# A change to a kernel

A Trainium2 kernel in raw Bass. Each change is traced through the code before it is run; then its result is given, and at the end why.

## The inputs

From the reference program:

~~~python
D_MODEL = 1024
BATCH = 1
SEQ = 128
DEPTH = 2
DEC_BATCH = 1
DEC_SEQ = 512
PAST_LEN = 128
GRID_W = 64
H_A = 4
D_A = 64
H_B = 4
D_B = 128
CONV_K = 5
CHUNK = 64
H_C = 4
D_C = 128
WIN_R = 8
WIN_C = 16
N_EXPERTS = 16
D_EXPERT = 1024
EC_FACTOR = 2
Q_BLOCK = 128
ROPE_BASE = 10000.0
EPS = 1e-6
NEG = -1e30
W_A = H_A * 2 * D_A
W_B = H_B * D_B
W_C = H_C * D_C
SPLIT_SIZES = (W_A, W_A, W_A,
               W_B, W_B, W_B, W_B,
               2 * H_B, 2 * H_B,
               W_C, W_C, W_C,
               D_MODEL, D_MODEL, D_MODEL)
D_IN = 3 * W_A + 4 * W_B + 4 * H_B + 3 * W_C + 3 * D_MODEL
kernel_name = 'hybrid_diffusion_prefix_trunk_step'
_drawn_inputs = setup_inputs
def setup_inputs(seed: int = 0) -> dict:
    key = jax.random.key(seed)
    keys = iter(jax.random.split(key, 40))
    def nrm(shape, scale):
        return jax.random.normal(next(keys), shape, jnp.float32) * scale
    D = D_MODEL
    dt = jnp.exp(jax.random.uniform(next(keys), (DEPTH, 2, H_B), jnp.float32, math.log(1e-3), math.log(1e-1)))
    return {
        'x_prompt': nrm((BATCH, SEQ, D), 1.0),
        'x_sample': nrm((DEC_BATCH, DEC_SEQ, D), 1.0),
        'c': nrm((DEC_BATCH, D), 1.0),
        'cache_diff_k': nrm((DEC_BATCH, DEPTH, PAST_LEN, H_A, 2 * D_A), 1.0),
        'cache_diff_v': nrm((DEC_BATCH, DEPTH, PAST_LEN, H_A, 2 * D_A), 1.0),
        'cache_na_k': nrm((DEC_BATCH, DEPTH, PAST_LEN, H_C, D_C), 1.0),
        'cache_na_v': nrm((DEC_BATCH, DEPTH, PAST_LEN, H_C, D_C), 1.0),
        'state_delta': nrm((DEC_BATCH, DEPTH, 2, H_B, D_B, D_B), 0.1),
        'c_ctx': nrm((D,), 1.0),
        'w_ada': nrm((DEPTH, D, 6 * D), 0.5 * D ** -0.5),
        'b_ada': nrm((DEPTH, 6 * D), 0.02),
        'g_norm1': 1.0 + nrm((DEPTH, D), 0.02),
        'g_norm2': 1.0 + nrm((DEPTH, D), 0.02),
        'w_in': nrm((DEPTH, D, D_IN), D ** -0.5),
        'conv_w': nrm((DEPTH, CONV_K, 3 * W_B), CONV_K ** -0.5),
        'a_log': jnp.log(jax.random.uniform(next(keys), (DEPTH, 2, H_B), jnp.float32, 1.0, 16.0)),
        'dt_bias': jnp.log(jnp.expm1(dt)),
        'g_onorm': 1.0 + nrm((DEPTH, D_B), 0.02),
        'lam_qk': nrm((DEPTH, 4, D_A), 0.1),
        'g_subln': 1.0 + nrm((DEPTH, 2 * D_A), 0.02),
        'rpb': nrm((DEPTH, H_C, 2 * WIN_R - 1, 2 * WIN_C - 1), 0.1),
        'w_br_a': nrm((DEPTH, W_A, D), W_A ** -0.5),
        'w_br_b': nrm((DEPTH, W_B, D), W_B ** -0.5),
        'w_br_c': nrm((DEPTH, W_C, D), W_C ** -0.5),
        'w_out': nrm((DEPTH, D, D), D ** -0.5),
        'w_router': nrm((DEPTH, D, N_EXPERTS), D ** -0.5),
        'w_e_gate': nrm((DEPTH, N_EXPERTS, D, D_EXPERT), D ** -0.5),
        'w_e_up': nrm((DEPTH, N_EXPERTS, D, D_EXPERT), D ** -0.5),
        'w_e_down': nrm((DEPTH, N_EXPERTS, D_EXPERT, D), D_EXPERT ** -0.5),
        'g_final': 1.0 + nrm((D,), 0.02),
    }
def setup_inputs(seed=0):
    import zlib
    import numpy as np
    out = dict(_drawn_inputs(seed))
    spreads = {}
    factors = {'cache_na_k': 3.719,
     'cache_na_v': 3.182,
     'state_delta': 3.342,
     'g_norm2': 6.615,
     'g_onorm': 8.0,
     'g_subln': 8.0,
     'rpb': 64.0,
     'g_final': 8.555}
    for name, (base, spread) in spreads.items():
        noise = np.random.default_rng([zlib.crc32(name.encode()), seed]).standard_normal(out[name].shape)
        drawn = base * np.exp(spread * noise) if base else spread * noise
        out[name] = __import__('jax').numpy.asarray(drawn.astype(out[name].dtype))
    for name, factor in factors.items():
        out[name] = (out[name] * factor).astype(out[name].dtype)
    return out
~~~

## The kernel

This version passes the check below. Parts that the changes do not touch are left out, as marked.

~~~python
import math
from contextlib import ExitStack
import numpy as np
import concourse.bass as bass
from concourse import mybir
F32 = mybir.dt.float32
U32 = mybir.dt.uint32
ALU = mybir.AluOpType
ACT = mybir.ActivationFunctionType
AX = mybir.AxisListType.X
P = 128
D = 1024
KD = D // P
DEPTH = 2
TS, TP = 512, 128
T = TS + TP
NT = T // P
NTS = TS // P
H = 4
BR = H * P
NE, DE = 16, 1024
SLS = 2 * TS // NE
SLP = 2 * TP // NE
SL = SLS + SLP
# ... lines 25 to 31 left out
EPS = 1e-6
# ... lines 33 to 62 left out
for _c, (_n, _i) in enumerate(PLAN):
# ... lines 64 to 75 left out
MOE_AT = {_m: _q for _q, _m in enumerate(MOE)}
NMOE = len(MOE)
MOE_DONE = {_m: _q + 1 + sum(_part == "d1" for _, _part in MOE[:_q + 1]) for _q, _m in enumerate(MOE)}
NDONE = NMOE + NE
LAYER_CHUNKS = PRE_CHUNKS + NMOE
FIRST_UNITS = 0
NROWS = 3
# ... lines 83 to 89 stand in the diff
assert PRE_CHUNKS % RING == 0 and NMOE % MRING == 0
def slot_of(c):
    l, q = c // LAYER_CHUNKS, c % LAYER_CHUNKS
    if q < PRE_CHUNKS:
        return q % RING, l * (PRE_CHUNKS // RING + NMOE // MRING) + q // RING + 1
    s, n = MSLOTS[(q - PRE_CHUNKS) % MRING], (q - PRE_CHUNKS) // MRING + 1
# ... lines 96 to 136 left out
def constants():
    c = np.zeros((P, CSTW + D + T), np.float32)
# ... lines 139 to 163 left out
    put("eps", np.full((P, 1), EPS))
    c[:, CSTW + D:] = np.arange(T)
# ... lines 166 to 170 left out
GAPS |= {(_i, _j): _q for _i in range(5) for _j, _q in enumerate(STEPS)}
# ... lines 172 to 182 left out
def drains():
    at, left, out = iter(fill_units()), 0, {}
    unit = next(at)
    left = unit[3]
    for gap, n in GAPS.items():
        out[gap] = []
        for _ in range(n):
# ... lines 190 to 192 left out
            if left == 0:
                out[gap].append(unit[:3])
                unit = next(at, None)
                left = unit[3] if unit else 0
# ... lines 197 to 204 left out
    out, at = {}, 0
# ... lines 206 to 253 left out
    def link(self, ins):
        self.mark(ins)
        self.wait()
def build(nc, A, O):
    with ExitStack() as ctx:
        sig = Signals(nc, ctx)
# ... lines 260 to 262 left out
        hT = sb("hT", KD * T)[:, :].rearrange("p (k t) -> p k t", k=KD)
# ... lines 264 to 284 left out
        def at(off, shape):
            n = int(np.prod(shape))
            v = arena[:, off:off + n]
            if len(shape) == 2:
                v = v.rearrange("p (a b) -> p a b", a=shape[0])
            if len(shape) == 3:
                v = v.rearrange("p (a b c) -> p a b c", a=shape[0], b=shape[1])
            return v
# ... lines 293 to 299 left out
        NS = 23880
        sqb, rt = at(NS, (2, T)), at(NS + 2 * T, (2, T))
# ... lines 302 to 312 left out
        for a, bufs in enumerate((GB, gL, gE)):
# ... lines 314 to 340 left out
        XE = [at(20992 + KD * (SLS + SLOTP) * i, (KD, SLS + SLOTP)) for i in range(2)]
        picked = [at(22528 + D * i, (D,)) for i in range(NROWS)]
        h2tok = at(15872, (NT, D))
# ... lines 344 to 347 left out
        best, slot = at(25760, (SL + 16,)), at(25856, (SL + 16,))
        gsam, gpro = at(25952, (NE,)), at(25968, (NE,))
        hid, hidp = at(12288, (512,)), at(12800, (256,))
        hidT, hidTp = at(13056, (4, 2, SLS)), at(13568, (2, 4, SLOTP))
        Y = [at(D * i, (D,)) for i in range(NROWS)]
        ysum = [at(3072 + D * t + 1024 * (t == NTS), (D,)) for t in range(NT)]
        iota, onehot = at(9856, (T,)), at(9216, (T,))
# ... lines 355 to 361 stand in the diff
        W = [work[:, 512 * i:512 * i + 512] for i in range(6)]
        SCORED = [(work[:, 1536 * i:1536 * i + T], work[:, 1536 * i + 2 * TS - TP:1536 * i + 3 * TS]) for i in range(2)]
        MAIN, CTX = (slice(0, TS), slice(TP, T)), (slice(TS, T), slice(0, TP))
        RPW = WINK + COLS
        scr = nc.dram_tensor("rpb_scratch", [DEPTH, H * (2 * WIN_R - 1), COLS * RPW], F32).ap()
        spill = nc.dram_tensor("spill", [DEPTH, len(SPILLED) + len(LATE), P, H * T], F32).ap()
        h2rows = [nc.dram_tensor(f"h2_rows{l}", [T, D], F32).ap() for l in range(DEPTH)]
        moesum = [nc.dram_tensor(f"moe_sum{l}", [T, D], F32).ap() for l in range(DEPTH)]
        gscr = nc.dram_tensor("decay_sums", [DEPTH, 2 * NT * H * P], F32).ap()
        nscr = nc.dram_tensor("delta_lower", [DEPTH, 2 * NT, 2, P, H * P], F32).ap()
        xspill = nc.dram_tensor("x_spill", [DEPTH, P, KD * T], F32).ap()
# ... lines 373 to 375 left out
        def tile_t(t):
            return slice(t * P, (t + 1) * P)
# ... lines 378 to 388 left out
        def last_banks(t):
            return ((W[0], W[1]), (W[3], W[4]), (W[2], W[5]))[t % 3]
# ... lines 391 to 404 left out
        lamc = sc[:, 188:189]
        lam4 = sc[:, 189:193]
        mx, nm, rs, cf = [[stat[:, 16 * i + a:16 * i + b] for i in range(2)] for a, b in ((0, 4), (4, 6), (6, 10), (10, 12))]
        mxp, nmp, rsp, cfp = [stat[:, 32 + 8 * i:40 + 8 * i] for i in range(4)]
        orms = sc[:, 220:240]
        sof = sc[:, 240:245]
# ... lines 411 to 417 stand in the diff
            def slot_free(c):
                l, q = c // LAYER_CHUNKS, c % LAYER_CHUNKS
                s = slot_of(c)[0]
                if q < PRE_CHUNKS + MRING and s == 3:
                    sp.wait_ge(sig["unit_computed"], unit_no(l, "wo"))
                elif q < PRE_CHUNKS + MRING and s == 4:
# ... lines 424 to 435 left out
            for l in range(DEPTH):
                def load_plan(q):
                    name, i = PLAN[q]
                    c = chunk_no(l, name, i)
                    if name == "ada":
                        if l and i == 1:
                            sp.wait_ge(sig["scattered"], 16 * SUMS * l)
# ... lines 443 to 489 left out
                sp.dma_start(xspill[l], xflat).then_inc(sig["x_moved"], 16)
# ... lines 491 to 504 left out
                sp.dma_start(O["new_diff_v"][0, l].rearrange("t h d -> t (h d)"), aV[:, NTS, :])\
# ... lines 506 to 538 left out
                for g in range(2, 6):
# ... lines 540 to 544 left out
                    if g == 2:
                        sp.dma_start(xflat, xspill[l]).then_inc(sig["x_moved"], 16)
# ... lines 547 to 551 left out
            for t in range(NT):
                sp.wait_ge(sig["y_ready"], t + 1)
                sp.dma_start(O["y_sample"][0, tile_t(t), :] if t < NTS else O["y_prompt"][0], ysum[t])\
                    .then_inc(sig["x_moved"], 16)
            sp.wait_ge(sig["x_moved"], 16 * (2 * DEPTH + NT))
        @block.gpsimd
        def _(pool):
# ... lines 559 to 561 left out
            for l in range(DEPTH):
# ... lines 563 to 577 left out
                if l:
                    pool.wait_ge(sig["x_added"], l * XADDS)
# ... lines 580 to 618 left out
                pool.wait_ge(sig["rows_cleared"], (1 + NROWS) * l + 1)
# ... lines 620 to 639 left out
                for i, (kk, vv) in enumerate((("cache_diff_k", "cache_diff_v"), ("cache_na_k", "cache_na_v"))):
# ... lines 641 to 645 left out
                def load_bias(h):
# ... lines 647 to 651 left out
                    for r in range(GROWS):
                        off = ((l * H + h) * (2 * WIN_R - 1) + WIN_R - 1 - r) * row + COLS - 1
                        pool.dma_start(bmt[h % 2][COLS * r:COLS * r + COLS, 0, :].rearrange("p (r x) -> p r x", r=GROWS),
                                       bass.AP(scr.tensor, off, [[RPW - 1, COLS], [row, GROWS], [1, WINK]]))\
                            .then_inc(sig[f"bias{h % 2}_loaded"], 16)
                def mask_bias(h):
                    b = bmt[h % 2]
                    raw = b[:, 0, :].rearrange("p (b a x) -> p a b x", b=NTS, a=2)
                    pool.wait_ge(sig[f"bias{h % 2}_loaded"], 16 * GROWS * (l * H // 2 + h // 2 + 1))
# ... lines 661 to 664 left out
                    for kind in range(3):
                        for half in range(2):
# ... lines 667 to 669 left out
                            if kind == 2 * half:
                                for s in range(2):
                                    x = slice(COLS // 2 * (1 - s), COLS // 2 * (2 - s))
                                    pool.tensor_tensor(out[:, 64 * s:64 * s + 64].rearrange("p (a b c) -> p a b c", a=2, b=NTS),
                                                       rel[:, :, :, x], mask[:, x].unsqueeze(1).unsqueeze(1)
                                                       .to_broadcast([P, 2, NTS, COLS // 2]),
                                                       ALU.add).then_inc(sig["bias_ready"], 1)
                            else:
                                pool.tensor_tensor(out.rearrange("p (a b c) -> p a b c", a=2, b=NTS), rel,
                                                   mask.unsqueeze(1).unsqueeze(1).to_broadcast([P, 2, NTS, COLS]), ALU.add)\
# ... lines 680 to 687 left out
                for b in range(NROWS):
                    pool.memset(picked[b][SLS:SLS + SLOTP, :], 0.0).then_inc(sig["rows_cleared"], 1)
                    pool.wait_ge(sig["rows_cleared"], (1 + NROWS) * l + b + 2)
                pool.wait_ge(sig["x_moved"], 16 * (2 * l + 2))
                for half in range(2):
# ... lines 693 to 696 left out
                    pool.tensor_tensor(x, x, xtmpp[:, half], ALU.add).then_inc(sig["prompt_added"], 1)
# ... lines 698 to 700 left out
                pool.indirect_dma_start(picked[0][0:SLS, :], None, h2rows[l][0:TS, :],
                                        bass.IndirectOffsetOnAxis(token[0:SLS, 0:1], 0))\
                    .then_inc(sig["rows0_loaded"], 16)
                pool.wait_ge(sig["rows0_loaded"], 16 * (l * len(range(0, NE + NROWS, NROWS)) + 1))
                pool.wait_ge(sig["prompt_rows_moved"], 32 * (l + 1))
                pool.wait_ge(sig["slots_ready"], 5 * l + 4)
                for e in range(NE + 1):
                    if e < NE:
                        if e >= NROWS:
                            pool.wait_ge(sig["rows_turned"], (NE + 1) * l + e - NROWS + 2)
                        rows, index = (slice(0, SL), token[:, e:e + 1]) if e else (slice(SLS, SL), first_prompt)
                        pool.indirect_dma_start(picked[e % NROWS][rows, :], None, h2rows[l],
                                                bass.IndirectOffsetOnAxis(index, 0))\
                            .then_inc(sig[f"rows{e % NROWS}_loaded"], 16)
                    if e == NROWS and l + 1 == DEPTH:
                        pool.wait_ge(sig["logits_rowed"], 2 * DEPTH)
                        pool.dma_start(frow, A["g_final"].partition_broadcast(P)).then_inc(sig["vectors_loaded"], 16)
                    if e >= 2:
                        s = e - 2
                        pool.wait_ge(sig["left_copied"], l * NE + s + 1)
                        pool.wait_ge(sig["right_copied"], l * NE + s + 1)
                        if s == 0:
                            pool.wait_ge(sig["sum_begun"], 16 * NT * (l + 1))
                        if l or s:
                            pool.wait_ge(sig["scattered"], 16 * (l * SUMS + s))
                        pool.indirect_dma_start(moesum[l], bass.IndirectOffsetOnAxis(token[:, s:s + 1], 0),
                                                Y[s % NROWS][0:SL, :], None, compute_op=ALU.add)\
                            .then_inc(sig["scattered"], 16)
# ... lines 729 to 734 stand in the diff
            tr = nc.tensor.transpose
            unit = [0]
            def begin(n):
                if n >= 2:
                    pe.wait_ge(sig["unit_emptied"], n - 1)
# ... lines 740 to 746 left out
            def project(l, name, i, src, kk=KD, wait=None, after=None):
                c = chunk_no(l, name, i)
                w = chunk_in(c)
                bank = begin(unit_no(l, name, i))
                for m in range(4):
                    for k in range(kk):
                        if wait and m == 0:
                            pe.wait_ge(*wait(k))
                        last = mm(bank[:, tile_t(m)], w[:, k, m * P:(m + 1) * P], src[:, k, TS:T],
# ... lines 756 to 759 left out
                for m in range(4):
                    bank = begin(unit_no(l, name, i, 1 + m))
                    for k in range(kk):
                        if wait and m == 0:
                            pe.wait_ge(*wait(KD + k))
                        last = mm(bank[:, :], w[:, k, m * P:(m + 1) * P], src[:, k, 0:TS],
# ... lines 766 to 791 left out
            def fill_rows(l, name, i):
                w = chunk_in(chunk_no(l, name, i))
                bank = begin(unit_no(l, name, i))
                for m in range(4):
                    for k in range(KD):
                        last = mm(bank[:, tile_t(m)], w[:, k, m * P:(m + 1) * P], hT[:, k, TS:T],
# ... lines 798 to 802 left out
                for m in range(4):
                    bank = begin(unit_no(l, name, i, 1 + m))
                    for k in range(KD):
                        last = mm(bank[:, :], w[:, k, m * P:(m + 1) * P], hT[:, k, 0:TS],
# ... lines 807 to 810 left out
            def fill_tokens(l, name, i):
                w = chunk_in(chunk_no(l, name, i))
                for t in range(NT):
                    big = begin(unit_no(l, name, i, t))
                    for k in range(KD):
                        last = mm(big[:, :], hT[:, k, tile_t(t)], w[:, k, :], start=k == 0, stop=k == KD - 1)
# ... lines 817 to 819 left out
            def late_units(l, i):
                for j in range(5):
# ... lines 822 to 825 left out
                    for s in range(KD):
                        if j == 0:
                            for k in range(4 * (s % 2), 4 * (s % 2) + 4):
                                m = s // 2
                                last = mm(ps[1][:, tile_t(m)], w[:, k, m * P:(m + 1) * P], hT[:, k, TS:T],
                                          start=k == 0, stop=k == KD - 1)
                        else:
                            last = mm(ps[1][:, :], w[:, s, (j - 1) * P:j * P], hT[:, s, 0:TS],
# ... lines 834 to 872 left out
            for l in range(DEPTH):
# ... lines 874 to 905 left out
                for i, s in enumerate(("qb", "kb", "vb", "zb")):
# ... lines 907 to 911 left out
                    project(l, s, 0, hT, wait=(lambda k: (sig["h_ready"], 2 * l * KD + k + 1)) if i == 0 else None,
# ... lines 913 to 1004 left out
                def branch(br):
# ... lines 1006 to 1054 left out
                    def weigh(h):
# ... lines 1056 to 1065 left out
                        else:
                            pe.wait_ge(sig["probs_copied"], NA * nb + 1 + NTS * (h + 1))
                            pe.wait_ge(sig["ctx_copied"], H * nb + h + 1)
                            bank = weighed(h)
# ... lines 1070 to 1119 left out
                def sub_sums():
                    for h in range(H):
                        pe.wait_ge(sig["tile_squared"], (H + 2) * l + h + 1)
# ... lines 1123 to 1137 left out
                for u in range(KD):
# ... lines 1139 to 1141 left out
                    bank = begin(wo_unit(l, half, m))
# ... lines 1143 to 1148 left out
                    if u == 4:
                        pe.wait_ge(sig["mod2_ready"], 2 * l + 2)
                        mm(W[0][:, 96:96 + 2 * NE], ones[:, :], wsum.rearrange("p g e -> p (g e)"), start=True, stop=True)
                        pe.wait_ge(sig["x_added"], XADDS * l + 4)
                        router_rows(0, W[2], slice(0, TS), 0)
                def wo_prompt(half, m):
                    bank = begin(wo_unit(l, half, None))
# ... lines 1156 to 1173 left out
                pe.wait_ge(sig["x_added"], XADDS * l + 8)
# ... lines 1175 to 1195 left out
                for half in range(2):
# ... lines 1197 to 1200 left out
                    pe.wait_ge(sig["tile_squared"], (H + 2) * l + H + half + 1)
# ... lines 1202 to 1218 left out
                tr(W[3][0:SLS, P:P + NE], slot[0:NE, 0:SLS], ident[0:NE, 0:NE]).then_inc(sig["slot_turned"], 1)
# ... lines 1220 to 1240 left out
                def turn_rows(e):
                    b = e % NROWS
                    pe.wait_ge(sig[f"rows{b}_loaded"], 16 * (l * len(range(b, NE, NROWS)) + e // NROWS + 1 + (b == 0) * (l + 1)))
# ... lines 1244 to 1247 left out
                def expert_chunk(e, part, runs=None):
                    n = moe_no(l, e, part)
                    w = chunk_in(l * LAYER_CHUNKS + PRE_CHUNKS + MOE_AT[e, part])\
                        .rearrange("p a b -> p (a b)").rearrange("p (k n) -> p k n", n=D)
                    kind, half = part[0], int(part[1])
                    big, low = dict(g=(ps[0], W[3]), u=(ps[1], W[4]), d=(W[2], W[5]))[kind]
                    if half == 0 and l * NE + e and (not runs or runs[0]):
# ... lines 1255 to 1258 left out
                        else:
                            pe.wait_ge(sig["left_copied"], l * NE + e)
                            pe.wait_ge(sig["right_copied"], l * NE + e)
# ... lines 1262 to 1270 left out
                    for wide in runs or ((True, False) if half == 0 else (False, True)):
                        for kk in range(4):
                            k = 4 * half + kk
                            x = hidT[:, kk, half, :] if kind == "d" else XE[e % 2][:, k, 0:SLS]
                            xp = hidTp[:, k % 2, k // 2, :] if kind == "d" else XE[e % 2][:, k, SLS:SLS + SLOTP]
# ... lines 1276 to 1296 left out
                pe.wait_ge(sig["rows0_loaded"], 16 * (l * len(range(0, NE + NROWS, NROWS)) + 1))
                turn_first(slice(0, SLS)).then_inc(sig["rows_turned"], 1)
# ... lines 1299 to 1302 left out
                pe.wait_ge(sig["rows0_loaded"], 16 * (l * len(range(0, NE + NROWS, NROWS)) + 2))
                turn_first(slice(SLS, SLS + SLOTP)).then_inc(sig["rows_turned"], 1)
# ... lines 1305 to 1323 left out
                final = Y[(NE - 1) % NROWS][0:SL, :]
                if l + 1 == DEPTH:
                    break
                modulate(l + 1, 0)
                pe.wait_ge(sig["left_copied"], NE * (l + 1))
                pe.wait_ge(sig["right_copied"], NE * (l + 1))
                pe.wait_ge(sig["scattered"], 16 * SUMS * (l + 1))
                for half in range(2):
                    for k in range(4):
                        mm(W[3 + half][:, tile_t(k)], ysum[NTS][:, tile_t(4 * half + k)], ident, start=True, stop=False)
                        last = mm(W[3 + half][:, tile_t(k)], final[:, tile_t(4 * half + k)], onehot[0:SL, TS:T],
                                  start=False, stop=True)
                    last.then_inc(sig["sum_turned"], 1)
                for k in range(KD):
                    if k >= 1:
                        pe.wait_ge(sig["x_added"], XADDS * (l + 1) - KD + k - 1)
                    mm(W[2 + 2 * (k % 2)][:, :], final[:, tile_t(k)], onehot[0:SL, 0:TS], start=True, stop=False)
                    for t in range(NTS):
                        last = mm(W[2 + 2 * (k % 2)][:, tile_t(t)], ysum[t][:, tile_t(k)], ident,
                                  start=False, stop=t == NTS - 1)
                    last.then_inc(sig["sum_turned"], 1)
                    if k in (1, 3, 5):
                        modulate(l + 1, (k + 1) // 2)
# ... lines 1347 to 1363 stand in the diff
            ch = Chain(act, sig["act_chain"])
            eps = C("eps")
            for half in range(2):
                act.dma_start(xT[:, 4 * half:4 * half + 4, :], A["x"][:, 4 * half:4 * half + 4, :])\
                    .then_inc(sig[f"x{half}_loaded"], 16)
            def unit(n):
# ... lines 1370 to 1375 left out
            def copy_unit(n, dst, f=ACT.Copy, scale=1.0):
                emptied(a_(dst, unit(n)[:, :], f, scale=scale))
# ... lines 1378 to 1385 left out
            def square(n, k, words=T):
                if k >= 2:
                    act.wait_ge(sig["square_added"], SQADDS * n + max(1, k - 2))
                a_(sqb[:, k % 2, 0:words], xT[:, k, 0:words], ACT.Square).then_inc(sig["squared"], 1)
            def root(n):
                act.wait_ge(sig["square_summed"], n + 1)
                act.wait_ge(sig["consts_loaded"], 16)
                a_(rt[:, 0, TS:T], W[1][:, 0:TP], ACT.Sqrt, bias=eps, scale=1.0 / D).then_inc(sig["rooted"], 1)
                a_(rt[:, 0, 0:TS], W[0][:, :], ACT.Sqrt, bias=eps, scale=1.0 / D).then_inc(sig["rooted"], 1)
            def norm(l):
                for k in range(KD):
                    act.wait_ge(sig["x_added"], XADDS * l - KD + k + 1)
# ... lines 1398 to 1402 left out
            def shift(n, base):
                for i, (g, cols) in enumerate(GRP[::-1]):
                    for k in range(KD):
                        act.wait_ge(sig["h_scaled"], (2 * n + i) * KD + k + 1)
                        a_(hT[:, k, cols], hT[:, k, cols], ACT.Identity, bias=mod[:, base + k, g:g + 1])\
# ... lines 1408 to 1420 left out
            for l in range(DEPTH):
                shift(l, 0)
                def drain(gap):
                    for name, i, j in DRAINS[gap]:
# ... lines 1425 to 1427 left out
                        if name == "ada":
                            if i % 4 == 3:
                                act.wait_ge(sig["x_moved"], 16 * (2 * l + 1))
# ... lines 1431 to 1433 left out
                        if n < NSTAGE:
                            act.wait_ge(sig["x_moved"], 16 * (2 * l + 1))
# ... lines 1436 to 1442 left out
                        else:
                            copy_unit(unit_no(l, name, i, j), stage[n % NSTAGE], scale=0.125 if name == "qa" else 1.0)
# ... lines 1445 to 1449 left out
                for i, s in enumerate(("qb", "kb", "vb")):
# ... lines 1451 to 1463 left out
                def keep_keys(t):
# ... lines 1465 to 1469 left out
                    for h in range(H):
                        last = a_(W[0][:, tile_t(h)], W[0][:, tile_t(h)], ACT.Square,
                                  accum_out=ssk[:, H * t + h:H * t + h + 1])
# ... lines 1473 to 1478 left out
                a_(gt2, gt2, ACT.Ln, bias=1.0).then_inc(sig["rates_ready"], 1)
# ... lines 1480 to 1492 left out
                a_(rk, rk, ACT.Sqrt).then_inc(sig["decays_ready"], 1)
# ... lines 1494 to 1527 left out
                a_(orms, orms, ACT.Sqrt).then_inc(sig["layer_rooted"], 1)
# ... lines 1529 to 1552 left out
                for br in range(2):
                    nb = 2 * l + br
                    def exps(i):
# ... lines 1556 to 1561 left out
                        if h < 0:
                            for g in range(H):
                                for c in range(2 - br):
                                    j = 2 * g + c
                                    last = a_(prob[p][:, c, tile_t(g)], s[2 * c][:, tile_t(g)], ACT.Exp,
                                              bias=nmp[:, j:j + 1], scale=1.0 if br == 0 else P ** -0.5,
                                              accum_out=rsp[:, j:j + 1])
                        elif br == 0:
                            for c in range(2):
                                last = a_(prob[p][:, c, :], SCORED[p][c], ACT.Exp, bias=nm[p][:, c:c + 1],
                                          accum_out=rs[p][:, c:c + 1])
# ... lines 1573 to 1630 left out
                for h in range(H):
                    a_(sq1[:, h, :], oaT[:, h, :], ACT.Square).then_inc(sig["tile_squared"], 1)
                for b, s in enumerate(BRANCHES):
                    for half in range(2):
# ... lines 1635 to 1640 left out
                        for m in range(4):
# ... lines 1642 to 1644 left out
                            if g == 1 and m == 1:
                                act.wait_ge(sig["sub_summed"], l + 1)
                                for h in range(H):
                                    a_(rt1[:, h, 0:TS], W[h][:, :], ACT.Sqrt, bias=eps, scale=1.0 / P)
                                a_(rt1[:, :, TS:T], h4(W[4]), ACT.Sqrt, bias=eps, scale=1.0 / P)\
# ... lines 1650 to 1653 left out
                switch_to(ACT.Sqrt)
                for u in range(KD):
                    emptied(a_(xtmp[:, u % 2, :], unit(wo_unit(l, u // 4, u % 4))[:, :], ACT.Copy,
                               scale=mod[:, 16 + u, 0:1]))
                    act.wait_ge(sig["x_added"], XADDS * l + u + 1)
                    square(2 * l + 1, u, TS)
                def route(i, tiles, cols, bank, sums):
                    act.wait_ge(sig["logits_rowed"], 2 * l + i + 1)
                    a_(affT[:, cols], bank[:, 0:cols.stop - cols.start], ACT.Copy).then_inc(sig["logits_copied"], 1)
                    act.wait_ge(sig["tokens_summed"], 2 * l + i + 1)
                    a_(rstd[:, tiles], sums[:, 0:tiles.stop - tiles.start], ACT.Sqrt, bias=eps, scale=1.0 / D)\
                        .then_inc(sig["tokens_rooted"], 1)
# ... lines 1666 to 1668 left out
                def gate_prompt(half):
                    bank = unit(wo_unit(l, half, None))
                    for k in range(4):
                        last = a_(xtmpp[:, half, k, :], bank[:, tile_t(k)], ACT.Copy, scale=mod[:, 16 + 4 * half + k, 1:2])
                    emptied(last)
                def keep_h(first, last_):
                    for n in range(first, last_):
                        t, half = n // 2, n % 2
                        act.wait_ge(sig["x_turned"], 4 * NT * l + n + 1)
                        a_(h2tok[:, t, 512 * half:512 * half + 512], W[4 + half][:, :], ACT.Copy, scale=rstd[:, t:t + 1])\
# ... lines 1679 to 1683 left out
                def keep_x(first, last_):
# ... lines 1685 to 1690 left out
                    for t in range(NT):
                        act.dma_start(moesum[l][tile_t(t), :], xrow[:, t, :]).then_inc(sig["sum_begun"], 16)
# ... lines 1693 to 1699 left out
                a_(sqp[:, 0:4, :], xT[:, 0:4, TS:T], ACT.Square).then_inc(sig["tile_squared"], 1)
                switch_to(ACT.Sqrt)
# ... lines 1702 to 1704 left out
                a_(sqp[:, 4:8, :], xT[:, 4:8, TS:T], ACT.Square).then_inc(sig["tile_squared"], 1)
# ... lines 1706 to 1708 left out
                act.dma_start(iota[0:SL, :], A["consts"][0:SL, CSTW + D:CSTW + D + T]).then_inc(sig["prompt_rows_moved"], 16)
# ... lines 1710 to 1723 left out
                    a_(hidTp, W[1][:, 0:256].rearrange("p (m q s) -> p m q s", m=2, q=4), ACT.Copy)\
                        .then_inc(sig["hidT_ready"], 1)
                for e in range(NE + 1):
                    if e:
                        copy_turned(e - 1)
                    if e < NE:
# ... lines 1730 to 1740 stand in the diff
            act.wait_ge(sig["scratch_moved"], 48 * DEPTH)
        @block.vector
        def _(dve):
            v_ = nc.vector
            ch = Chain(dve, sig["vec_chain"])
            TT, TSC, STT = v_.tensor_tensor, v_.tensor_scalar, v_.scalar_tensor_tensor
# ... lines 1747 to 1750 left out
            def norm_root(n, g):
                dve.wait_ge(sig["rooted"], 2 * n + 2 - g)
                cols = GRP[g][1]
                ch.link(v_.reciprocal(rt[:, 0, cols], rt[:, 0, cols]))
            def add_square(n, k, words=T):
                if 1 <= k < KD - 1:
# ... lines 1757 to 1760 left out
                    TT(total, total if k > 1 else sqb[:, 0, 0:words], sqb[:, k % 2, 0:words], ALU.add)\
                        .then_inc(sig["square_added"], 1)
            def norm_scale(g, col):
                cols = GRP[g][1]
                for k in range(KD):
                    STT(hT[:, k, cols], xT[:, k, cols], col(k, g), rt[:, 0, cols], ALU.mult, ALU.mult)\
# ... lines 1767 to 1776 left out
            for l in range(DEPTH):
# ... lines 1778 to 1786 left out
                ch.link(TT(mod[:, 0:16, :], mod[:, 0:16, :],
                           vcol[:, 0:16].unsqueeze(2).to_broadcast([P, 16, 2]), ALU.add))
                ch.link(STT(amod[:, 0], mod[:, 8:16, :], 1.0, vcol[:, V_G1:V_G1 + 8].unsqueeze(2).to_broadcast([P, KD, 2]),
                            ALU.add, ALU.mult))
# ... lines 1791 to 1803 left out
                for i, s in enumerate(("qb", "kb", "vb")):
                    for h in range(H):
# ... lines 1806 to 1811 left out
                        ch.link(TSC(dst, src[:, 0:T + 4], taps[0], None, ALU.mult))
                        for j in range(1, CONV):
                            last = STT(dst, src[:, j:j + T + 4], taps[j], dst, ALU.mult, ALU.add)
# ... lines 1815 to 1822 left out
                ch.link(TT(by_tile(gt1), ab[:, :, 0:8].rearrange("p t (d h) -> p t d h", d=2),
                           dtb.unsqueeze(1).to_broadcast([P, NT, 8]).rearrange("p t (d h) -> p t d h", d=2), ALU.add))
                STT(gt2, gt1, -1.0, gt1, ALU.mult, ALU.max).then_inc(sig["dt_abs"], 1)
                dve.wait_ge(sig["rates_ready"], 2 * l + 2)
                ch.mark(TSC(beta, beta, 1.0, None, ALU.add))
                ch.link(STT(gt1, gt1, 0.0, gt2, ALU.max, ALU.add))
                for d in range(2):
                    g, x = [y[:, 20 * d:20 * d + 20].rearrange("p (t h) -> p t h", t=NT) for y in (gg, gt1)]
                    last = STT(g, x, -1.0, nega[:, 4 * d:4 * d + 4].unsqueeze(1).to_broadcast([P, NT, H]), ALU.mult, ALU.mult)
                last.then_inc(sig["g_ready"], 1)
                ch.mark(v_.reciprocal(beta, beta))
# ... lines 1834 to 1908 left out
                def rotate(hook):
                    for (name, j), part in ROTATIONS[hook]:
# ... lines 1911 to 1921 left out
                        else:
                            TT(x, x, rot, ALU.add).then_inc(sig["rotated"], 1)
                for p in range(NG // 2):
# ... lines 1925 to 1964 left out
                    for a, (d, t, st) in enumerate(two):
                        ch.link(TT(gO[a], gO[a], h4(W[2 + a]), ALU.add))
                        ot = otok[:, t, :].rearrange("p (h c) -> p h c", h=H)
                        if ADDS[2 * p + a]:
                            dve.wait_ge(sig["o_added"], 2 * n + a)
                            TT(ot, ot, gO[a], ALU.add).then_inc(sig["o_added"], 1)
# ... lines 1971 to 1975 left out
                STT(orms, orms, 1.0 / P, ssq, ALU.mult, ALU.add).then_inc(sig["token_sums"], 1)
# ... lines 1977 to 1993 left out
                for br in range(2):
                    nb = 2 * l + br
                    if br:
# ... lines 1997 to 1999 left out
                        STT(amod[:, 1], mod[:, 32:40, :], 1.0, vcol[:, V_G2:V_G2 + 8].unsqueeze(2).to_broadcast([P, KD, 2]),
                            ALU.add, ALU.mult).then_inc(sig["mod2_ready"], 1)
# ... lines 2002 to 2005 left out
                    def maxima(i):
# ... lines 2007 to 2010 left out
                        if h < 0:
# ... lines 2012 to 2015 left out
                            scale = -1.0 if br == 0 else -P ** -0.5
                            mn = nmp.rearrange("p (g c) -> p g c", c=2)[:, :, 0:2 - br]
                            TSC(mn, m[:, :, 0:2 - br], scale, None, ALU.mult).then_inc(sig["maxima_ready"], 1)
# ... lines 2019 to 2032 left out
                    def combine(i):
# ... lines 2034 to 2040 left out
                        if h < 0:
# ... lines 2042 to 2046 left out
                            if br == 0:
# ... lines 2048 to 2050 left out
                                TT(cm, pc[0], cm, ALU.add).then_inc(sig["probs_ready"], 1)
# ... lines 2052 to 2055 left out
                        if br == 0:
# ... lines 2057 to 2059 left out
                            STT(comb[p], prob[p][:, 0, MAIN[0]], cf[p][:, 0:1], prob[p][:, 1, MAIN[1]], ALU.mult, ALU.add)\
                                .then_inc(sig["probs_ready"], 1)
                        else:
                            ch.link(v_.reciprocal(cf[p][:, 0:1], rs[p][:, 0:1]))
                            ch.mark(TSC(x, prob[p][:, 0, 2 * P:3 * P], cf[p][:, 0:1], None, ALU.mult))
                            TSC(comb[p][:, 0:2 * P], prob[p][:, 0, 0:2 * P], cf[p][:, 0:1], None, ALU.mult)\
# ... lines 2066 to 2073 left out
                def scale_sub(h):
                    if h == 0:
                        dve.wait_ge(sig["layer_rooted"], 3 * l + 3)
                        ch.link(TSC(vcol[:, V_GS:V_GS + 1], vcol[:, V_GS:V_GS + 1], 1.0 - lam0, None, ALU.mult))
                    ch.link(v_.reciprocal(rt1[:, h, :], rt1[:, h, :]))
                    STT(oaT[:, h, :], oaT[:, h, :], vcol[:, V_GS:V_GS + 1], rt1[:, h, :], ALU.mult, ALU.mult)\
                        .then_inc(sig["sub_scaled"], 1)
                dve.wait_ge(sig["late_stored"], 160 * (l + 1))
                for b in range(3):
                    for half in range(2):
                        def merge(dst, gate, prod):
                            if b == 0:
                                TT(dst, gate, prod, ALU.mult).then_inc(sig["merged_ready"], 1)
                            else:
                                ch.link(TT(prod, gate, prod, ALU.mult))
                                TT(dst, dst, prod, ALU.add).then_inc(sig["merged_ready"], 1)
# ... lines 2090 to 2103 left out
                v_.tensor_reduce(wsum, wsh.rearrange("p k g e -> p g e k"), AX, ALU.add)
# ... lines 2105 to 2108 left out
                ch.mark(v_.memset(best[0:NE, SL:SL + 16], 0.0))
                ch.link(v_.memset(slot[0:NE, SL:SL + 16], 0.0))
                dve.wait_ge(sig["x_moved"], 16 * (2 * l + 2))
                for u in range(KD):
                    dve.wait_ge(sig["unit_emptied"], wo_unit(l, u // 4, u % 4) + 1)
                    x = xT[:, u, 0:TS]
                    TT(x, x, xtmp[:, u % 2, :], ALU.add).then_inc(sig["x_added"], 1)
                    add_square(2 * l + 1, u, TS)
                def route(i, tiles):
# ... lines 2118 to 2123 left out
                    dve.wait_ge(sig["tokens_rooted"], 2 * l + i + 1)
                    ch.link(v_.reciprocal(rstd[:, tiles], rstd[:, tiles]))
                    dve.wait_ge(sig["logits_computed"], 2 * l + i + 1)
                    ch.link(TT(lg, folded, spread(rstd), ALU.mult))
                    ch.link(TT(lg, lg, added, ALU.add))
                    ch.link(v_.tensor_reduce(sof[:, tiles], lg, AX, ALU.max))
                    TT(lg, lg, spread(sof), ALU.subtract).then_inc(sig["logits_shifted"], 1)
                def shares(i, tiles):
# ... lines 2132 to 2134 left out
                    ch.link(v_.tensor_reduce(sof[:, tiles], aff[:, tiles, :], AX, ALU.add))
                    ch.link(v_.reciprocal(sof[:, tiles], sof[:, tiles]))
# ... lines 2137 to 2148 left out
                for i in range(SLS // 8):
                    pick(slice(0, TS), 0, i, SLS // 8 - 1)
                v_.tensor_copy(slot[0:NE, 0:SLS], rank[:, 0:SLS]).then_inc(sig["slots_ready"], 1)
                route(1, slice(NTS, NT))
                dve.wait_ge(sig["slot_turned"], 4 * l + 1)
                v_.tensor_copy(token[0:SLS, :], W[3][0:SLS, P:P + NE]).then_inc(sig["slots_ready"], 1)
                shares(1, slice(NTS, NT))
                dve.wait_ge(sig["aff_turned"], 2 * l + 2)
                ch.link(v_.tensor_copy(affK[0:NE, TS:T], W[3][0:NE, 2 * P:3 * P]))
                for i in range(SLP // 8):
                    pick(slice(TS, T), SLS, i, SLP // 8 - 1)
# ... lines 2160 to 2165 stand in the diff
                v_.tensor_copy(gpro, W[5][:, 0:NE]).then_inc(sig["slots_ready"], 1)
                def gate_up(e):
                    dve.wait_ge(sig["moe_computed"], moe_no(l, e, "u1") + 1)
                    dve.wait_ge(sig["hid_gated"], l * NE + e + 1)
                    TT(hid, ps[1][:, :], hid, ALU.mult)
                    TT(hidp, W[4][:, 0:256], hidp, ALU.mult).then_inc(sig["hid_ready"], 1)
                def modulate_rows(e, part=slice(0, 2)):
# ... lines 2173 to 2177 left out
                    groups = ((0, slice(0, SLS)), (1, slice(SLS, SLS + SLOTP)))
                    for b in range(2):
                        turned = W[b][:, 0:4 * (SLS + SLOTP)].rearrange("p (k s) -> p k s", k=4)
                        for g, cols in groups[part]:
                            scale = amod[:, 1, 4 * b:4 * b + 4, g].unsqueeze(2).to_broadcast([P, 4, cols.stop - cols.start])
                            ch.mark(TT(x[:, 4 * b:4 * b + 4, cols], turned[:, :, cols], scale, ALU.mult))
                    ch.wait()
                    for g, cols in groups[part]:
                        add = mod[:, 24:32, g].unsqueeze(2).to_broadcast([P, KD, cols.stop - cols.start])
                        last = TT(x[:, :, cols], x[:, :, cols], add, ALU.add)
                    last.then_inc(sig["xe_ready"], 1)
                def copy_rows(e):
                    dve.wait_ge(sig["moe_computed"], moe_no(l, e, "d1"))
                    dve.wait_ge(sig["slots_ready"], 5 * l + 5)
                    dve.wait_ge(sig["gates_ready"], l + 1)
                    if e >= NROWS:
                        dve.wait_ge(sig["scattered"], 16 * (l * SUMS + e - NROWS + 1))
                    y = Y[e % NROWS]
                    for c in range(4):
                        r = slice(SLOTP * c, SLOTP * c + SLOTP)
                        STT(y[SLS:SLS + SLOTP, 256 * c:256 * c + 256], W[5][r, 0:256], gpro[r, e:e + 1], gatep[r, :],
                            ALU.mult, ALU.mult)
                    dve.wait_ge(sig["moe_computed"], moe_no(l, e, "d1") + 1)
                    for half in range(2):
                        r = slice(SLS * half, SLS * half + SLS)
                        STT(y[0:SLS, 512 * half:512 * half + 512], W[2][r, :], gsam[r, e:e + 1], gates[r, :],
                            ALU.mult, ALU.mult).then_inc(sig[("left_copied", "right_copied")[half]], 1)
                modulate_rows(0, slice(0, 1))
                dve.wait_ge(sig["slots_ready"], 5 * l + 5)
                ch.link(v_.tensor_copy(aff[0:SL, 0, 0:1], token[:, NE - 1:NE]))
                dve.wait_ge(sig["prompt_rows_moved"], 32 * (l + 1))
# ... lines 2209 to 2215 stand in the diff
                    if e < NE:
                        gate_up(e)
                if l + 1 == DEPTH:
                    break
                for half in range(2):
                    dve.wait_ge(sig["sum_turned"], (KD + 2) * l + half + 1)
# ... lines 2222 to 2224 left out
                    last.then_inc(sig["x_added"], 1)
                for k in range(KD):
                    dve.wait_ge(sig["sum_turned"], (KD + 2) * l + 3 + k)
                    x = xT[:, k, 0:TS]
                    v_.tensor_copy(x, W[2 + 2 * (k % 2)][:, :]).then_inc(sig["x_added"], 1)
                    add_square(2 * l + 2, k - 1)
                keep_vectors(l + 1)
                dve.wait_ge(sig["x_added"], XADDS * (l + 1))
            def finish(t):
                dve.wait_ge(sig["tokens_rooted"], 2 * DEPTH + t + 1)
                ch.link(v_.reciprocal(orms[:, t:t + 1], orms[:, t:t + 1]))
# ... lines 2236 to 2250 stand in the diff
def laid_out(inputs):
    a = {name: np.asarray(x) for name, x in inputs.items()}
    out = {}
    def chunks(w, n):
        return w.reshape(DEPTH, w.shape[1] // P, P, n, 512).transpose(0, 3, 2, 1, 4)
    for name in ("w_e_gate", "w_e_up", "w_e_down"):
        out[name] = a.pop(name).reshape(DEPTH, NE, 2, KD // 2, P, D).transpose(0, 1, 2, 4, 3, 5)
    def columns_of(v):
        return v.reshape(DEPTH, -1, P).transpose(0, 2, 1)
    w, ab = a.pop("w_in"), SEG["ab"]
    out["w_in"] = chunks(np.concatenate([w[:, :, :ab], w[:, :, ab + 16:]], 2), 16)
    out["w_ab"] = w[:, :, ab:ab + 16].reshape(DEPTH, KD, P, 16).transpose(0, 2, 1, 3)
    out["w_router"] = a.pop("w_router").reshape(DEPTH, KD, P, NE).transpose(0, 2, 1, 3)
# ... lines 2264 to 2266 left out
    out["cond"] = np.stack([a.pop("c")[0], a.pop("c_ctx").reshape(D)]).reshape(2, KD, P).transpose(2, 0, 1)
    out["vectors"] = np.concatenate([columns_of(a.pop(n)) for n in ("b_ada", "g_norm1", "g_norm2", "conv_w", "g_onorm", "g_subln")], 2)
    return {**a, **out, "consts": constants()}
def kernel(**inputs):
# ... lines 2271 to 2273 left out
    arrays, A, O = {}, {}, {}
    for name, a in laid_out(inputs).items():
        a = np.ascontiguousarray(a)
        arrays[f"in_{name}"] = a
        A[name] = nc.dram_tensor(f"in_{name}", a.shape, F32, kind="ExternalInput").ap()
    for name, shape in _OUTS:
        O[name] = nc.dram_tensor(f"out_{name}", shape, F32, kind="ExternalOutput").ap()
    build(nc, A, O)
    r = run_bass_kernel_spmd(nc, [arrays], core_ids=[0])
    return tuple(r.results[0][f"out_{name}"] for name, _ in _OUTS)
~~~

## The check

Each version is built for the chip and then run in the instruction-level simulator with its race detector on. The run must end, and the outputs must be finite and agree with the reference within bounds. A version can fail by a data race, a semaphore race, a deadlock, NaN or inf, wrong values, a read of memory that it has not written, or a refusal by the build. The simulator fills memory that was never written with NaN and refuses most reads of bytes that still belong to an earlier tile.

## Change 1, to the kernel above

~~~diff
--- before.py
+++ after.py
@@ -83,7 +83,7 @@
 XTURNS = 4 * NT
 SUMS = NT + NE - 1
 XADDS = 10 + KD
-LAST_ADDS = XADDS * (DEPTH - 1) + KD
+LAST_ADDS = XADDS * (DEPTH - 1)
 SQADDS = KD - 2
 MSLOTS = (0, 3, 1, 2, 4, 5)
 MRING = len(MSLOTS)
@@ -355,7 +355,8 @@
         gates, gatep = at(15104, (512,)), at(15616, (256,))
         xrow = hT.rearrange("p k t -> p (k t)").rearrange("p (t d) -> p t d", t=NT)
         frow = at(10496, (D,))
-        ysq = at(NS, (D,))
+        tflat = hT.rearrange("p k t -> p (k t)")
+        ysq, late_rows = tflat[:, 0:D], tflat[:, D:2 * D]
         cond = at(5120, (2, KD))
         ps = [ctx.enter_context(nc.psum_tensor(f"unit{i}", [P, 512], F32)) for i in range(2)]
         work = ctx.enter_context(nc.psum_tensor("work", [P, 6 * 512], F32))
@@ -411,7 +412,7 @@
         rstd = sc[:, 245:250]
         slotu = ctx.enter_context(nc.sbuf_tensor("slotu", [P, SL + NE], U32))
         rank, token = slotu[0:NE, 0:SL], slotu[0:SL, SL:SL + NE]
-        first_prompt = slotu[0:SLP, 0:1]
+        first_prompt, last_prompt = slotu[0:SLP, 0:1], slotu[0:SLP, 1:2]
         block = ctx.enter_context(nc.Block())
         @block.sync
         def _(sp):
@@ -729,6 +730,15 @@
                 pool.wait_ge(sig["scattered"], 16 * (SUMS * (l + 1) - NT))
                 for t in range(NT):
                     pool.dma_start(ysum[NTS - t], moesum[l][tile_t(NTS - t), :]).then_inc(sig["scattered"], 16)
+            pool.indirect_dma_start(late_rows[0:SL, :], None, moesum[DEPTH - 1],
+                                    bass.IndirectOffsetOnAxis(token[:, NE - 1:NE], 0)).then_inc(sig["late_rows_loaded"], 16)
+            pool.wait_ge(sig["y_ready"], NT + 1)
+            pool.wait_ge(sig["x_moved"], 16 * (2 * DEPTH + NT))
+            pool.indirect_dma_start(O["y_sample"][0], bass.IndirectOffsetOnAxis(token[0:SLS, NE - 1:NE], 0),
+                                    late_rows[0:SLS, :], None).then_inc(sig["late_rows_loaded"], 16)
+            pool.indirect_dma_start(O["y_prompt"][0], bass.IndirectOffsetOnAxis(last_prompt, 0),
+                                    late_rows[SLS:SL, :], None).then_inc(sig["late_rows_loaded"], 16)
+            pool.wait_ge(sig["late_rows_loaded"], 48)
         @block.tensor
         def _(pe):
             mm = nc.tensor.matmul
@@ -1347,17 +1357,6 @@
                 norm_sum(2 * l + 2)
                 for _ in fold(l + 1, 3):
                     pass
-            pe.wait_ge(sig["left_copied"], NE * DEPTH)
-            for t in range(NT):
-                left, right = last_banks(t)
-                if t >= 3:
-                    pe.wait_ge(sig["x_added"], LAST_ADDS + t - 2)
-                mm(left[:, :], onehot[0:SL, tile_t(t)], final[:, 0:512], start=True, stop=True)\
-                    .then_inc(sig["sum_turned"], 1)
-                if t == 0:
-                    pe.wait_ge(sig["right_copied"], NE * DEPTH)
-                mm(right[:, :], onehot[0:SL, tile_t(t)], final[:, 512:1024], start=True, stop=True)\
-                    .then_inc(sig["sum_turned"], 1)
         @block.scalar
         def _(act):
             a_ = nc.scalar.activation
@@ -1730,11 +1729,19 @@
                         gate_hidden(e)
                 if l + 1 < DEPTH:
                     norm(l + 1)
+            act.wait_ge(sig["scattered"], 16 * SUMS * DEPTH)
             for t in range(NT):
-                act.wait_ge(sig["x_added"], LAST_ADDS + t + 1)
                 ch.link(a_(ysq, ysum[t], ACT.Square, accum_out=orms[:, t:t + 1]))
                 a_(orms[:, t:t + 1], orms[:, t:t + 1], ACT.Sqrt, bias=eps, scale=1.0 / D)\
                     .then_inc(sig["tokens_rooted"], 1)
+            for half in range(2):
+                act.wait_ge(sig["x_added"], LAST_ADDS + half + 1)
+                a_(ysq[0:SL, 512 * half:512 * half + 512], late_rows[0:SL, 512 * half:512 * half + 512], ACT.Square,
+                   accum_out=orms[0:SL, NT + half:NT + half + 1]).then_inc(sig["tile_squared"], 1)
+            act.wait_ge(sig["tile_squared"], (H + 2) * DEPTH + 2)
+            act.wait_ge(sig["x_added"], LAST_ADDS + 3)
+            a_(orms[0:SL, NT + 1:NT + 2], orms[0:SL, NT + 1:NT + 2], ACT.Sqrt, bias=orms[0:SL, NT:NT + 1], scale=1.0 / D)\
+                .then_inc(sig["tokens_rooted"], 1)
             act.wait_ge(sig["new_k_stored"], 32 * DEPTH)
             act.wait_ge(sig["new_v_stored"], 32 * DEPTH)
             act.wait_ge(sig["state_stored"], 32 * DEPTH)
@@ -2160,6 +2167,8 @@
                 TSC(slot[0:NE, SLS:SL], rank[:, SLS:SL], float(TS), None, ALU.add).then_inc(sig["slots_ready"], 1)
                 dve.wait_ge(sig["slot_turned"], 4 * l + 3)
                 v_.tensor_copy(first_prompt, W[3][0:SLP, P + NE:P + NE + 1])
+                if l + 1 == DEPTH:
+                    TSC(last_prompt, W[3][0:SLP, P + 2 * NE - 1:P + 2 * NE], -float(TS), None, ALU.add)
                 v_.tensor_copy(token[SLS:SL, :], W[3][SLS:SL, P:P + NE]).then_inc(sig["slots_ready"], 1)
                 dve.wait_ge(sig["slot_turned"], 4 * l + 4)
                 v_.tensor_copy(gsam, W[2][:, 0:NE])
@@ -2209,7 +2218,7 @@
                 ch.link(TSC(onehot[0:SL, :], iota[0:SL, :], aff[0:SL, 0, 0:1], None, ALU.is_equal))
                 modulate_rows(0, slice(1, 2))
                 for e in range(NE + 1):
-                    if e:
+                    if e and (e < NE or l + 1 < DEPTH):
                         copy_rows(e - 1)
                     if e + 1 < NE:
                         modulate_rows(e + 1)
@@ -2236,15 +2245,24 @@
                 STT(ysum[t], ysum[t], orms[:, t:t + 1], frow, ALU.mult, ALU.mult).then_inc(sig["y_ready"], 1)
             dve.wait_ge(sig["vectors_loaded"], 16 * DEPTH + 16)
             dve.wait_ge(sig["scattered"], 16 * SUMS * DEPTH)
-            for t in range(NT):
-                for half, bank in enumerate(last_banks(t)):
-                    dve.wait_ge(sig["sum_turned"], (KD + 2) * (DEPTH - 1) + 2 * t + half + 1)
-                    x = ysum[t][:, 512 * half:512 * half + 512]
-                    last = TT(x, bank[:, :], x, ALU.add)
-                last.then_inc(sig["x_added"], 1)
-                if t:
-                    finish(t - 1)
-            finish(NT - 1)
+            for t in range(3):
+                finish(t)
+            copy_rows(NE - 1)
+            final = Y[(NE - 1) % NROWS]
+            dve.wait_ge(sig["left_copied"], NE * DEPTH)
+            dve.wait_ge(sig["right_copied"], NE * DEPTH)
+            dve.wait_ge(sig["late_rows_loaded"], 16)
+            for half in range(2):
+                x = late_rows[0:SL, 512 * half:512 * half + 512]
+                TT(x, x, final[0:SL, 512 * half:512 * half + 512], ALU.add).then_inc(sig["x_added"], 1)
+            dve.wait_ge(sig["tile_squared"], (H + 2) * DEPTH + 1)
+            TSC(orms[0:SL, NT:NT + 1], orms[0:SL, NT:NT + 1], 1.0 / D, EPS, ALU.mult, ALU.add).then_inc(sig["x_added"], 1)
+            for t in range(3, NT):
+                finish(t)
+            dve.wait_ge(sig["tokens_rooted"], 2 * DEPTH + NT + 1)
+            ch.link(v_.reciprocal(orms[0:SL, NT + 1:NT + 2], orms[0:SL, NT + 1:NT + 2]))
+            STT(late_rows[0:SL, :], late_rows[0:SL, :], orms[0:SL, NT + 1:NT + 2], frow[0:SL, :], ALU.mult, ALU.mult)\
+                .then_inc(sig["y_ready"], 1)
 _OUTS = [("y_prompt", (1, TP, D)), ("y_sample", (1, TS, D)), ("new_diff_k", (1, DEPTH, TP, H, P)),
          ("new_diff_v", (1, DEPTH, TP, H, P)), ("new_na_k", (1, DEPTH, TP, H, P)),
          ("new_na_v", (1, DEPTH, TP, H, P)), ("new_state_delta", (1, DEPTH, 2, H, P, P))]
~~~

### Trace

1. The diff, in order.
 - `LAST_ADDS` drops its `+ KD` term; this is a threshold on `x_added`.
 - `ysq` moves from `at(NS, (D,))` to `tflat[:, 0:D]`. `late_rows` is new at `tflat[:, D:2 * D]`, inside `hT`.
 - `last_prompt` is new, `slotu[0:SLP, 1:2]`.
 - Pool gains a gather from `moesum[DEPTH - 1]` into `late_rows`, then two scatters into `O`, all on `late_rows_loaded`.
 - PE loses the final one-hot matmuls into `last_banks` and their `sum_turned` increments.
 - ACT waits on `scattered` instead of `x_added` for the `ysum` squares, then squares two halves of `late_rows` and takes one root.
 - DVE writes `last_prompt`, skips `copy_rows(15)` in the last layer's loop and calls it in a new tail, which adds `final` to `late_rows` and scales it.

2. Sizes: SLS = 64, SLP = 16, SL = 80, NT = 5, KD = 8, XADDS = 18, SUMS = 20. `hT` is KD*T = 5120 words, so `tflat[:, 0:2048]` fits. `orms` is `sc[:, 220:240]`, 20 columns, so columns 5 and 6 exist. No arena growth occurs.

3. Does the gather see complete sums? Pool's scatters run s = 0..14, that is 15 of SUMS = 20. Pool waits `16 * (SUMS * (l + 1) - NT)`, which for l = 1 is 16*35: all 15 expert scatters of the last layer. The five `ysum` loads and the gather only read `moesum`. Expert 15 is absent from it, and the tail adds that. This closes on that wait.

4. Is `hT` free for `late_rows` and `ysq`? In the MoE phase it is `xrow`, whose DMAs into `moesum` increment `sum_begun`. Pool waits `16 * NT * (l + 1)` at s == 0, long before the gather. ACT's `scattered >= 16*40` comes behind those same scatters, so `ysq` is also ordered after the row stores.

5. Index operands. `last_prompt` aliases column 1 of `rank`, whose `[0:SLS]` part was copied to `slot` earlier. It is written from `W[3][0:SLP, P + 2 * NE - 1:P + 2 * NE]`, the neighbour of `first_prompt`'s source at `P + NE`, expert 15 if the transpose there is 16 wide. That transpose is in left-out lines. The value carries +512 from `TSC(slot..., float(TS))`, so subtracting TS gives 0..127. The write precedes the `slots_ready` increment on the following copy. DVE reads PSUM and writes SBUF, which is legal. Scatter indices of one expert should be distinct picks, as the Trainium skill's page "DMA: Bandwidth & Descriptors" demands within one DMA.

6. Could delaying `copy_rows(15)` deadlock? Scatter s = 14 needs `left_copied >= l * NE + 15`, from `copy_rows(14)`, run at e = 15. DVE's `scattered` wait needs only that. PE's expert 15 waits `left_copied >= l * NE + 15` too. ACT's loop ends with `copy_turned(15)` before its new wait. The variable `l` is 1 after the break, so `copy_rows(15)` waits `scattered >= 16 * (20 + 13)`, already met. No cycle appears.

7. Tail on `ysum`: ACT squares `ysum[t]`, roots, and increments `tokens_rooted`; DVE's `finish(t)` waits `2 * DEPTH + t + 1` = 5..9, then scales in place. Both engines waited for all loads. `Y[0]` is words 0..1023, `ysum` starts at 3072, `frow` is 10496..11519: disjoint.

8. Output order: Pool waits `y_ready >= 6` and `x_moved >= 16 * 9`, so all five plain stores have landed before the scatters overwrite rows. `late_rows_loaded` goes 16, then 48; DVE's wait for 16 comes before the increment that lets the scatters start. These orders close.

9. Now the `x_added` count. In layer 0, DVE increments 8 times in the `for u in range(KD)` loop, twice for `half` and 8 times for `k`: 18 = XADDS. In layer 1 the `u` loop adds 8 more and DVE breaks before the others. On entering the tail, `x_added` is 18 + 8 = 26, which is what the old `XADDS * (DEPTH - 1) + KD` gave. The new constant is 18.

10. Does ACT still wait for DVE's late adds? Its lines are `act.wait_ge(sig["x_added"], LAST_ADDS + half + 1)`, so 19 and 20. These values are reached at u = 0 and u = 1 of layer 1's output-projection loop. DVE's `TT(x, x, final[...], ALU.add)` calls produce 27 and 28. Thus both waits are already satisfied when ACT arrives.

11. Could another wait cover the read of `late_rows`? ACT's preceding wait is `scattered >= 16 * SUMS * DEPTH`, which covers the expert scatters and the `ysum` loads, not the gather. The gather is issued after those loads and increments `late_rows_loaded`, which ACT never waits on. The `tokens_rooted` chain runs from ACT to DVE, the wrong direction. DVE must finish three `finish` calls, `copy_rows(15)` and several waits before its add, while ACT needs only its five squares and roots. So ACT's square of `late_rows[0:SL, 0:512]` is unordered against both the gather's write and DVE's in-place add.

12. The third wait has the same gap: `LAST_ADDS + 3` = 21 was passed at u = 2, while the `TSC` on `orms[0:SL, 5]` is increment 29. ACT's `Sqrt` reads that column as bias after waiting only for its own `tile_squared >= 14`, so it is unordered with DVE's write. DVE's wait `tile_squared >= 13` is met by ACT without help, so the run does not hang.

13. Would the unordered read give uninitialized bytes instead? `hT` was filled by `xrow` earlier in the layer, so those bytes are finite and written. Wrong norms for expert 15's rows may also follow, but the unordered pair exists on every schedule and the race detector is on.

14. Forecast: the lowered `LAST_ADDS` leaves ACT's three waits eight increments too low, so reads of `late_rows` and `orms` race with DVE and with the Pool gather. That ranks above wrong values, which depend on timing. Build, deadlock and index checks close on the printed lines, apart from the left-out transpose width. A data race is expected.

Verdict before the run: it fails with a data race (chance of passing: 4 in 100).

### Result

The version failed with a data race.

~~~text
RaceCondition: Single-core race (core 0)
READ(hT) without proper synchronization with prior op WRITE(hT) that updates late_rows_loaded to 16, but this READ only waited on late_rows_loaded >= 0. The prior op is SDMA packets on SWDGE queue 0 (qPoolDynamic) engines 0,1,2,3,4,5,6,7,8,9,10,11,12,13,14,15 (#288 on engine 0).
Prior Instruction I-1723 :  PL DMACopy out=[dt.float32@hT_set+1024:[[5120, 80], [1, 1024]]] in=[dt.float32@moe_sum1_set:[[1024, 640], [1, 1024]], dt.uint32@slotu_set+95:[[96, 80], [1, 1]], R[Pool_last_index_1721]] queue=qPoolDynamic mode=Copy oob_is_err=True cce_op=AluOpType.bypass single_packet=False ant_dge_precooked=False  update:S[late_rows_loaded]+=16
Current Instruction I-16967 : ACT Activation wait:S[x_added]>=19 out=[dt.float32@hT_set:[[5120, 80], [1, 512]], dt.float32@sc_set+225:[[520, 80], [1, 1]]] in=[dt.float32@hT_set+1024:[[5120, 80], [1, 512]], 0, 1, 0] func=ActivationFunctionType.Square  update:S[tile_squared]++1
~~~

## Trying a fix

Steps 9 to 11 found this fault. The message's current instruction, ACT's `Square`, waits for `x_added` 19, not DVE's increment 27, so nothing orders it after the gather into `late_rows` (hT+1024). Restoring `KD` in `LAST_ADDS` also mends step 12's wait.

~~~diff
--- before.py
+++ after.py
@@ -84,5 +84,5 @@
 SUMS = NT + NE - 1
 XADDS = 10 + KD
-LAST_ADDS = XADDS * (DEPTH - 1)
+LAST_ADDS = XADDS * (DEPTH - 1) + KD
 SQADDS = KD - 2
 MSLOTS = (0, 3, 1, 2, 4, 5)
~~~

ACT's waits become 27, 28 and 29, DVE's two adds and its `TSC`. DVE adds only after `late_rows_loaded` reaches 16, so the gather is ordered too. DVE needs `tile_squared` 13 for increment 29, and ACT gives that after 27, so no cycle forms. The scatters wait for `y_ready` 6 and `x_moved` 144. What remains is an index or value fault in the new output path that the race hid; the printed counts show none. Chance of passing: 88 in 100.

The patched version passed the check.

The run confirms the patch: with `KD` back in `LAST_ADDS` the version passed the check; it was not run on a chip. The patch cures the fault and adds no more order than the tail needs, and nothing of the change is given up, since that line was itself the slip. Adding `KD` inside ACT's tail waits would serve as well, as the printed lines use `LAST_ADDS` nowhere else. The one hunk was tested alone.

## Why change 1 failed

The rule that decides the case: a wait for at least a count does not order what follows it behind a later increment when the increments before that one can already reach the count. It follows from how a running semaphore counts. The Trainium skill's page "Trainium Architecture — The Big Picture" says that engines synchronise only through semaphores. Before the change, `+ KD` put ACT's waits above all of layer 1's loop increments. A chip could square old or half-added rows, so it would be harmed too (not run).

The trace in hindsight. Steps 9 to 11 decided it, and they hold. Step 11 names both the gather and DVE's add as unordered with the Square; the message names the gather.

Step 5 rested on a left-out transpose width for `last_prompt`; the patched version keeps those lines and passed, which settles that doubt in the simulator. What steps 3, 4, 6, 7 and 8 found in order stands in the patched version too. The second pair, in step 12, has the same cause and was never reported on its own; the patched version lacks it. The wrong norms of step 13 were not observed, since the run stopped at the race.

To carry over. When a change edits a base constant for waits on a running semaphore, recount every increment up to that point, including a last layer that breaks out early, and check that each wait's count cannot be reached before the increment it is meant to wait for.
